# A change to a kernel

A Trainium2 kernel in raw Bass. Each change is traced through the code before it is run; then its result is given, and at the end why.

## The inputs

From the reference program:

~~~python
D_MODEL = 1024
BATCH = 1
SEQ = 1024
DEPTH = 1
HEAD_DIM = 64
BLOCK = 128
A_Q_HEADS = 6
A_KV_HEADS = 2
WINDOW = 128
A_WIDTH = A_Q_HEADS * HEAD_DIM
A_KV_WIDTH = A_KV_HEADS * HEAD_DIM
B_HEADS = 4
B_WIDTH = B_HEADS * HEAD_DIM
DECAY_RANK = 64
ICLR_RANK = 64
GATE_RANK = 128
GN_EPS = 64e-5
C_HEADS = 6
C_WIDTH = C_HEADS * HEAD_DIM
MIX_WIDTH = A_WIDTH + B_WIDTH + C_WIDTH
A_COLS = A_WIDTH + 2 * A_KV_WIDTH
B_COLS = 3 * B_WIDTH + DECAY_RANK + ICLR_RANK + GATE_RANK
C_COLS = 3 * C_WIDTH
IN_COLS = A_COLS + B_COLS + C_COLS
NUM_BUCKETS = 32
MAX_EXACT = NUM_BUCKETS // 2
MAX_DISTANCE = 128
N_EXPERTS = 16
N_GROUPS = 4
EXPERTS_PER_GROUP = N_EXPERTS // N_GROUPS
TOP_K = 2
D_FF_EXPERT = 256
LN_EPS = 1e-5
ALPHA = (2 * DEPTH) ** 0.25
BETA_INIT = (8 * DEPTH) ** -0.25
kernel_name = "hybrid_swa_rwkv7_stickbreak_grouped_moe"
_drawn_inputs = setup_inputs
def setup_inputs(seed: int = 0) -> dict:
    key = jax.random.key(seed)
    ks = iter(jax.random.split(key, 40))
    f32 = jnp.float32
    L = DEPTH
    nrm = lambda shape, s: jax.random.normal(next(ks), shape, f32) * s
    uni = lambda shape, lo, hi: jax.random.uniform(next(ks), shape, f32, lo, hi)
    return {
        "x": nrm((BATCH, SEQ, D_MODEL), 1.0),
        "ln0_g": 1.0 + nrm((D_MODEL,), 0.02),
        "ln0_b": nrm((D_MODEL,), 0.02),
        "w_in": nrm((L, D_MODEL, IN_COLS), D_MODEL ** -0.5),
        "w_out": nrm((L, MIX_WIDTH, D_MODEL), MIX_WIDTH ** -0.5 * BETA_INIT),
        "sinks": nrm((L, A_Q_HEADS), 0.5),
        "rel_bias": nrm((NUM_BUCKETS, A_Q_HEADS), 0.5),
        "shift_mu": uni((L, B_COLS), 0.0, 1.0),
        "decay_w0": uni((L, B_WIDTH), -6.0, -1.0),
        "decay_up": nrm((L, DECAY_RANK, B_WIDTH), 0.5 * DECAY_RANK ** -0.5),
        "iclr_a0": nrm((L, B_WIDTH), 0.1),
        "iclr_up": nrm((L, ICLR_RANK, B_WIDTH), ICLR_RANK ** -0.5),
        "gate_up": nrm((L, GATE_RANK, B_WIDTH), GATE_RANK ** -0.5),
        "k_k": 0.85 + nrm((L, B_WIDTH), 0.05),
        "k_a": 1.0 + nrm((L, B_WIDTH), 0.05),
        "r_k": nrm((L, B_HEADS, HEAD_DIM), 0.1),
        "lnx_g": 1.0 + nrm((L, B_WIDTH), 0.02),
        "lnx_b": nrm((L, B_WIDTH), 0.02),
        "ln1_g": 1.0 + nrm((L, D_MODEL), 0.02),
        "ln1_b": nrm((L, D_MODEL), 0.02),
        "router_w": nrm((D_MODEL, N_EXPERTS), D_MODEL ** -0.5),
        "router_bias": nrm((N_EXPERTS,), 0.01),
        "w_gate": nrm((L, N_EXPERTS, D_MODEL, D_FF_EXPERT), D_MODEL ** -0.5),
        "w_up": nrm((L, N_EXPERTS, D_MODEL, D_FF_EXPERT), D_MODEL ** -0.5),
        "w_down": nrm((L, N_EXPERTS, D_FF_EXPERT, D_MODEL), D_FF_EXPERT ** -0.5 * BETA_INIT),
        "ln2_g": 1.0 + nrm((L, D_MODEL), 0.02),
        "ln2_b": nrm((L, D_MODEL), 0.02),
    }
def setup_inputs(seed=0):
    import zlib
    import numpy as np
    out = dict(_drawn_inputs(seed))
    spreads = {}
    factors = {'sinks': 8.0,
     'decay_up': 3.05,
     'iclr_a0': 2.899,
     'lnx_g': 4.725,
     'lnx_b': 4.782,
     'ln2_g': 2.802,
     'ln2_b': 2.803}
    for name, (base, spread) in spreads.items():
        noise = np.random.default_rng([zlib.crc32(name.encode()), seed]).standard_normal(out[name].shape)
        drawn = base * np.exp(spread * noise) if base else spread * noise
        out[name] = __import__('jax').numpy.asarray(drawn.astype(out[name].dtype))
    for name, factor in factors.items():
        out[name] = (out[name] * factor).astype(out[name].dtype)
    return out
~~~

## The kernel

This version passes the check below. Parts that the changes do not touch are left out, as marked.

~~~python
from contextlib import ExitStack
import numpy as np
import concourse.bass as bass
from concourse import mybir
F32 = mybir.dt.float32
I32 = mybir.dt.int32
F32R = mybir.dt.float32r
U32 = mybir.dt.uint32
ALU = mybir.AluOpType
ACT = mybir.ActivationFunctionType
AX = mybir.AxisListType.X
P = 128
T = 1024
D = 1024
NT, ND = T // P, D // P
HALF = 512
HD = 64
CH = 64
# ... lines 19 to 31 left out
PC = {}
# ... lines 33 to 63 left out
    return np.concatenate([hot, outside], axis=1)
CONST = {}
# ... lines 66 to 76 left out
    return np.concatenate(out, axis=1).astype(np.int32)
N_LEVELS = 5
class Memory:
    def __init__(self, nc, start, end=229344):
        self.nc, self.at, self.end = nc, start, end
    def put(self, name, shape, dtype=F32):
        t = self.nc.alloc_sbuf_tensor_at(name, shape, dtype, offset=self.at)
        size = 4 * int(np.prod(shape[1:]))
        self.at += -(-size // 32) * 32
        assert self.at <= self.end, (name, self.at)
        return t
def bcast(ap, *dims):
    return bass.AP(ap.tensor, ap.offset, [list(ap.ap[0])] + [list(d) for d in dims])
def normalise_input(nc, ctx, x, ln_rows, w_cm, C, params, x_sb, hT, H, mem):
    sem = lambda n: ctx.enter_context(nc.semaphore(n))
    gb = H["gb"]
    stats = mem.put("ln0_stats", [P, NT, 12])
    mv = mem.put("ln0_mv", [P, NT, 2])
    std = mem.put("ln0_std", [P, NT])
    rstd = mem.put("ln0_rstd", [P, NT])
    x_in = [sem(f"x_in{i}") for i in range(NT)]
    const_in = sem("const_in")
    stat, aggr, std_done, rstd_done = sem("ln0_stat"), sem("ln0_aggr"), sem("ln0_std"), sem("ln0_rstd")
    xT_done, hT_done = sem("xT_done"), sem("hT_done")
    xn_done, rows_in, w_in = H["xn_done"], H["rows_in"], H["w_in"]
    const_sb, const_d, par_sb, par_d, mask_sb, mask_d = params
    with ExitStack() as inner:
        bank = [inner.enter_context(nc.psum_tensor(f"xT{d}", [P, HALF], F32)) for d in range(ND)]
        with nc.Block() as block:
            @block.sync
            def _(sp):
                for i in range(NT):
                    sp.dma_start(x_sb[:, i, :], x[i * P:(i + 1) * P, :]).then_inc(x_in[i], 16)
                for t in range(2):
                    sp.dma_start(H["w_ring"][:, t, :], w_cm[t]).then_inc(w_in[t], 16)
            @block.scalar
            def _(act):
                act.dma_start(const_sb[:], const_d).then_inc(const_in, 16)
                act.dma_start(par_sb[:], par_d).then_inc(const_in, 16)
                act.dma_start(mask_sb[:], mask_d).then_inc(const_in, 16)
                for k in range(2):
                    act.dma_start(gb[:, k, :], ln_rows[k:k + 1, :].to_broadcast([P, D])).then_inc(rows_in, 16)
# ... lines 119 to 126 left out
                                       bias=C("ln0_b", d), scale=C("ln0_g", d)).then_inc(hT_done, 1)
            @block.vector
            def _(dve):
                for half in range(2):
                    for i in range(4 * half, 4 * half + 4):
                        dve.wait_ge(x_in[i], 16)
                        for k in range(2):
                            dve.bn_stats(stats[:, i, 6 * k:6 * k + 6],
                                         x_sb[:, i, k * HALF:(k + 1) * HALF]).then_inc(stat, 1)
                        dve.wait_ge(stat, 2 * i + 2)
                        dve.bn_aggr(mv[:, i, :], stats[:, i, :]).then_inc(aggr, 1)
# ... lines 138 to 140 left out
                    for i in range(4 * half, 4 * half + 4):
                        dve.tensor_scalar(x_sb[:, i, :], x_sb[:, i, :], mv[:, i, 0:1], rstd[:, i:i + 1],
                                          ALU.subtract, ALU.mult).then_inc(xn_done, 1)
# ... lines 144 to 159 left out
def project(nc, ctx, w_cm, w_v, up_d, gate_d, qk_dram, h_dram, C, hT, pm, v_tok, R, H, mem):
    sem = lambda n: ctx.enter_context(nc.semaphore(n))
    AR, bt, bh, kh, gT, PT, bonus = (R[n] for n in ("AR", "bt", "bh", "kh", "g", "PT", "bonus"))
    wv_sb = R["wv"]
    w_ring, hb, gb, x_sb = H["w_ring"], H["hb"], H["gb"], H["x_sb"]
# ... lines 165 to 169 left out
    aT = mem.put("iclr", [P, 2, T])
# ... lines 171 to 177 left out
    w_in = H["w_in"]
# ... lines 179 to 183 left out
    stored = [sem("qk_stored0"), sem("qk_stored1")]
# ... lines 185 to 417 left out
def rwkv(nc, ctx, qk_dram, qk, qk_in, C, masks, pm, R, mixT, mem):
    sem = lambda n: ctx.enter_context(nc.semaphore(n))
# ... lines 420 to 426 left out
    X = mem.put("inverse", [P, 2, 4, P])
# ... lines 428 to 434 left out
    z_done, s_done, y_done, y_out = sem("z_done"), sem("s_done"), sem("y_done"), sem("y_out")
# ... lines 436 to 438 left out
        at = kind * 256 + ar * P
# ... lines 440 to 561 left out
                def step(name, st, i):
                    n = i // 2
                    B = bank[3 * st:3 * st + 3]
                    done = kept_act[st]
                    act.wait_ge(made[st], upto(MADE, n, "turn" if name in ("a_tok", "bh_tok") else name))
                    if name == "a_tok":
                        act.copy(XR[:, i, :, 0, :], B[0][:, 0:256].rearrange("p (h d) -> p h d", h=4)).then_inc(done, 1)
                    elif name == "bh_tok":
                        act.copy(bh_tok[:, i, :], B[0][:, 256:512]).then_inc(done, 1)
                    elif name[0] == "X":
                        act.copy(X[:, st, :, :], cols4(B[0][:])).then_inc(done, 1)
                    elif name[0] == "T":
                        act.copy(Tm[:, st, :, :], cols4(B[1][:])).then_inc(done, 1)
                    else:
                        act.copy(GU[:, st, :, :, :].rearrange("p a h d -> p h a d"),
                                 B[1][:].rearrange("p (h a d) -> p h a d", h=4, a=2)).then_inc(done, 1)
# ... lines 578 to 589 left out
                def step(name, st, i):
                    n = i // 2
                    B = bank[3 * st:3 * st + 3]
                    done = kept_dve[st]
                    was_made = lambda x: dve.wait_ge(made[st], upto(MADE, n, x))
                    own = lambda x: dve.wait_ge(done, upto(KEPT_DVE, n, x))
                    if name == "kh_tok":
                        was_made("turn")
                        dve.tensor_copy(kh_tok[:, i, :], B[1][:, 0:256]).then_inc(done, 1)
                    elif name == "v_tok":
                        dve.tensor_copy(v_tok[:, i, :], B[1][:, 256:512]).then_inc(done, 1)
                    elif name == "AV":
                        was_made("AV")
                        dve.tensor_copy(XR[:, i, :, 1, :],
                                        B[1][:, 0:256].rearrange("p (h d) -> p h d", h=4)).then_inc(done, 1)
                    elif name[0] == "A":
                        was_made(name)
                        if name == "A0" and i >= 2:
                            dve.wait_ge(y_done, i - 1)
                        dve.tensor_tensor(Am[:, st, int(name[1]), :], B[int(name[1]) % 3][:], C("chunk_mask"),
                                          ALU.mult).then_inc(done, 1)
                    elif name == "level0":
                        own("A3")
                        dve.tensor_tensor(XT[:, st, :, :], Am[:, st, :, 256:256 + P],
                                          bcast(C("level0"), [0, 4], [1, P]), ALU.mult).then_inc(done, 1)
                    elif name == "XT0":
                        own("level0")
                        dve.tensor_tensor(XT[:, st, :, :], XT[:, st, :, :], bcast(C("ident"), [0, 4], [1, P]),
                                          ALU.add).then_inc(done, 1)
                    elif name[0] == "Y":
                        was_made(name)
                        level = int(name[1]) - 1
                        dve.copy_predicated(XT[:, st, :, :], bcast(masks[:, level * P:(level + 1) * P], [0, 4], [1, P]),
                                            cols4(B[2][:])).then_inc(done, 1)
                    elif name == "RT":
                        was_made("RT")
                        dve.tensor_tensor(RT[:, st, :, :], B[2][:, 0:256].rearrange("p (g t) -> p g t", g=2),
                                          AR[:, :, i, 1, :], ALU.add).then_inc(done, 1)
                    else:
                        was_made("MT")
                        q = int(name[2])
                        cc, g = q // 2, q % 2
                        dve.scalar_tensor_tensor(MT[:, st, q, :], C("ident"), PT[:, g, 2 * i + cc:2 * i + cc + 1],
                                                 B[cc][:, g * P:(g + 1) * P], ALU.mult, ALU.add).then_inc(done, 1)
# ... lines 634 to 641 left out
UNITS = [(h, qg, kb) for h in range(6) for qg in range(2) for kb in range(4 * qg + 3, -1, -1)]
GN_FIRST, GN_EVERY, GN_LAGS = 6, 12, 8
def attend(nc, ctx, w_out_d, w_out, w_out_in, qk_dram, toep_dram, rel_d, hot_d, sinks_d, C, masks, v_tok, mixT, R, qk, qk_in, mem, upper):
    sem = lambda n: ctx.enter_context(nc.semaphore(n))
# ... lines 646 to 649 left out
    sp = mem.put("softplus", [P, ring, HALF])
# ... lines 651 to 660 left out
    late = Memory(nc, start, late_end)
# ... lines 662 to 679 left out
    first = [kb == 4 * qg + 3 for _, qg, kb in UNITS]
# ... lines 681 to 689 left out
        g, half = v // 2, v % 2
# ... lines 691 to 693 left out
    with ExitStack() as inner:
        gb = inner.enter_context(nc.psum_tensor("norm_bank", [P, HALF], F32))
# ... lines 696 to 879 left out
    with ExitStack() as inner:
# ... lines 881 to 883 left out
        blocks = lambda n: (1,) if n == 0 else (0, 1)
        keys = [slice(P, 256) if n == 0 else slice(0, 256) for n in range(NT)]
        with nc.Block() as block:
# ... lines 887 to 953 left out
            def _(dve):
                def row(n, j):
                    return st[:, n % 2, j, 0:6]
# ... lines 957 to 972 left out
                def normalise(n):
# ... lines 974 to 977 left out
                    dve.reciprocal(row(n, 5), row(n, 4)).then_inc(stat2, 1)
# ... lines 979 to 984 left out
                for n in range(NT + 1):
# ... lines 986 to 989 left out
                    if n:
                        dve.wait_ge(o_made, n)
                        dve.tensor_copy(mixT[:, 0:3, (n - 1) * P:n * P],
                                        ob[:, 0:3 * P].rearrange("p (j q) -> p j q", j=3)).then_inc(o_kept, 1)
# ... lines 994 to 1008 stand in the diff
def routing_constants():
    c = np.zeros((1, N_ROUTE), np.float32)
    c[0, 0:16] = np.arange(16)
# ... lines 1012 to 1040 stand in the diff
                                        offset=r_at + 4 * TOP_K * NT * SLOT_BLOCKS)
    big = lambda n: mem.put(n, [P, NT, 16])
    score, sel, selm, t16, oh1, oh2, both, base, rank = (
        big(n) for n in ("score", "sel", "sel_in_group", "t16", "first_choice", "second_choice", "both", "base", "rank"))
    n_e = mem.put("n_e", [P, 16])
    hi = mem.put("hi", [P, NT, 4, 2])
# ... lines 1047 to 1053 stand in the diff
    par_in = sem("route_in")
    m_made, resid, ln_stat, ln_aggr, ln_std, ln_rstd, xn = (sem(f"ln1_{n}") for n in (
        "m", "resid", "stat", "aggr", "std", "rstd", "xn"))
    xT_made, xT_kept, r_made, h1_mul, h1_done = (sem(n) for n in ("rt_xT_made", "rt_xT_kept", "rt_made", "h1_mul", "h1_done"))
    h1_out, ids_done, ids_summed = sem("h1_out"), sem("ids_done"), sem("ids_summed")
    scored, routed, counted, ranked = sem("scored"), sem("routed"), sem("counted"), sem("ranked")
    with ExitStack() as inner:
        mb = [inner.enter_context(nc.psum_tensor(f"m{b}", [P, HALF], F32)) for b in range(4)]
        xb = [inner.enter_context(nc.psum_tensor(f"rx{b}", [P, HALF], F32)) for b in range(2)]
        rbk = inner.enter_context(nc.psum_tensor("router_bank", [P, HALF], F32))
        cb = inner.enter_context(nc.psum_tensor("count_bank", [P, HALF], F32))
        with nc.Block() as block:
            @block.sync
            def _(sp):
                def load_h(i):
                    sp.dma_start(hb[:, i % 2, :], h_dram[i * P:(i + 1) * P, :]).then_inc(h_in[i % 2], 16)
                for i in range(2):
                    load_h(i)
                for k in range(4):
                    sp.dma_start(rows[:, k, :], rows4[k:k + 1, :].to_broadcast([P, D])).then_inc(par_in, 16)
                sp.dma_start(rw[:].rearrange("p k e -> p (k e)"), rw_d).then_inc(par_in, 16)
                sp.dma_start(rb[:], rb_d.to_broadcast([P, 16])).then_inc(par_in, 16)
                sp.dma_start(rc[:], route_d.to_broadcast([P, N_ROUTE])).then_inc(par_in, 16)
                for i in range(2, NT):
                    sp.wait_ge(resid, 2 * (i - 1))
                    load_h(i)
                    sp.wait_ge(h1_done, i - 1)
                    sp.dma_start(h1_dram[(i - 2) * P:(i - 1) * P, :], h1[:, i - 2, :]).then_inc(h1_out, 16)
# ... lines 1082 to 1089 stand in the diff
                def mix(i, between=None):
                    for half in range(2):
                        if half and between is not None:
# ... lines 1093 to 1100 left out
                def turn(i):
# ... lines 1102 to 1156 left out
            def _(dve):
# ... lines 1158 to 1186 left out
                for name in ROUTE_STEPS:
# ... lines 1188 to 1215 left out
                        ins = dve.tensor_tensor(t16[:], bcast(row("group16"), [0, NT], [1, 16]), per_token(gbest), ALU.is_equal)
# ... lines 1217 to 1262 left out
                        ins = dve.tensor_tensor_scan(ends, C("ones")[:, 0:16], blocks, 0.0, ALU.mult, ALU.add)
# ... lines 1264 to 1271 left out
                    elif name in ("sum1", "sum2"):
                        ins = dve.tensor_reduce(m1 if name == "sum1" else m2, t16[:], AX, ALU.add)
                    elif name in ("int1", "int2"):
# ... lines 1275 to 1288 stand in the diff
                        ins = dve.tensor_copy(plan[:], plan_f[0:1, :])
                    elif name == "ids_f":
                        dve.wait_ge(ids_done, 2 * TOP_K)
                        ins = dve.tensor_copy(ids_f[:], ids[:])
# ... lines 1293 to 1301 left out
                    elif name == "in_block":
                        dve.wait_ge(h1_mul, NT)
                        dve.wait_ge(xT_made, NT)
                        ins = dve.tensor_tensor(in_block[:], bcast(row("blocks"), [0, TOP_K * NT], [1, SLOT_BLOCKS]),
                                                bcast(flat(where[:, 0, :, :]), [1, TOP_K * NT], [0, SLOT_BLOCKS]), ALU.is_equal)
# ... lines 1307 to 1313 left out
                        ins = dve.tensor_copy(K["ids"][:, :, 0], summed[:, :, 0])
                    elif name == "slot_ids1":
                        ins = dve.tensor_scalar(K["ids"][:, :, 1], summed[:, :, 1], float(SPARE_ROW), None, ALU.add)
                    ins.then_inc(routed, 1)
                    n += 1
ROUTE_STEPS = ["sel", "hi", "lo", "top", "hi_min", "lo_max", "second", "gsum", "gmax", "g_is", "g_cand", "g_index",
               "in_group", "outside", "selm", "max1", "is1", "cand1", "index1", "hot1",
               "without1", "max2", "is2", "cand2", "index2", "hot2", "both", "s1", "w1", "s2", "w2", "wsum",
               "wrec", "gate1", "gate2", "base0", "base1", "base2", "base3", "base4", "base5", "base6", "base7",
               "base8", "rank", "edges", "blocks", "ends", "starts", "start_slots", "slot", "slot1", "sum1", "int1",
# ... lines 1324 to 1365 stand in the diff
        ab = inner.enter_context(nc.psum_tensor("act_bank", [P, HALF], F32))
        yb = [inner.enter_context(nc.psum_tensor(f"y_bank{b}", [P, HALF], F32)) for b in range(4)]
        with nc.Block() as block:
            @block.sync
# ... lines 1370 to 1385 stand in the diff
            @block.gpsimd
            def _(pool):
                def gather(s, b, uses):
                    wait(pool, xT_made, s - 1)
                    wait(pool, x_in[b], 16 * uses)
                    pool.tensor_copy(idx_x[:, b, :], idx[:, bass.ds(s, 1), :].rearrange("p o two -> p (o two)")).then_inc(idx_x_made, 1)
                    pool.wait_ge(idx_x_made, s + 1)
                    pool.tensor_tensor(turn[:], C("ones")[:, 0:1], C("ones")[:, 0:1], ALU.add)
                    pool.indirect_dma_start(xg[:, b, :], None, h1_dram,
                                            bass.IndirectOffsetOnAxis(ap=idx_x[:, b, 0:1], axis=0)).then_inc(x_in[b], 16)
                def scatter(s, b, uses):
                    wait(pool, y_out[b], 16 * uses)
                    pool.tensor_copy(idx_y[:, b, :], idx[:, bass.ds(s, 1), :].rearrange("p o two -> p (o two)")).then_inc(idx_y_made, 1)
                    pool.wait_ge(idx_y_made, s + 1)
# ... lines 1400 to 1562 stand in the diff
    R = 3
    yg = mem.put("y_rows", [P, R, TOP_K, D])
    f = mem.put("sum", [P, R, D])
    o = mem.put("normed", [P, R, D])
# ... lines 1567 to 1574 left out
    with nc.Block() as block:
        @block.sync
        def _(sp):
            def load(i):
                if i >= R:
                    sp.wait_ge(y2_done, i - R + 1)
                for k in range(TOP_K):
                    sp.dma_start(yg[:, i % R, k, :], y_dram[k * T + i * P:k * T + (i + 1) * P, :]
                                 ).then_inc(y_in[i % R], 16)
# ... lines 1584 to 1594 left out
        def _(act):
            def first(i):
# ... lines 1597 to 1645 left out
def hybrid_decoder(nc, d, out, dbg=None, stop=None):
    h_dram = nc.dram_tensor("h_scratch", [T, D], F32).ap()
    toep_dram = nc.dram_tensor("toeplitz_scratch", [6, P, N_TOEPLITZ], F32).ap()
    h1_dram = nc.dram_tensor("h1_scratch", [T, D], F32).ap()
    y_dram = nc.dram_tensor("y_scratch", [SPARE_ROW + 1, D], F32).ap()
    qk_dram = nc.dram_tensor("qk_scratch", [N_CM - N_B, P, T], F32).ap()
    with ExitStack() as ctx:
# ... lines 1653 to 1656 left out
        def C(name, k=0, n=None):
            if name in CONST:
                at, width = CONST[name]
                return const_sb[:, at:at + width]
            at = PC[name][0] + k
            return par_sb[:, at:at + (n or 1)]
# ... lines 1663 to 1673 left out
        zone = keep.at
        hT = keep.put("hT", [P, ND, T])
        mixT = nc.alloc_sbuf_tensor_at("mixT", [P, ND, T], F32, offset=zone)
        work = keep.at
# ... lines 1678 to 1681 left out
        w_out = nc.alloc_sbuf_tensor_at("w_out", [P, ND, D], F32, offset=work)
        w_out_in = ctx.enter_context(nc.semaphore("w_out_in"))
        qk = nc.alloc_sbuf_tensor_at("qk_ahead", [P, 2, 2, T], F32, offset=spent)
        qk_in = [ctx.enter_context(nc.semaphore(f"qk_in{b}")) for b in range(2)]
        ar_at = spent + 4 * N_B * T
        H = {"x_sb": pm, "w_ring": nc.alloc_sbuf_tensor_at("w_ring", [P, 2, ND * P], F32, offset=work),
             "hb": nc.alloc_sbuf_tensor_at("h_rows", [P, 2, D], F32, offset=ar_at),
             "gb": nc.alloc_sbuf_tensor_at("ln0_rows", [P, 2, D], F32, offset=ar_at + 8 * D)}
        for name in ("xn_done", "rows_in"):
            H[name] = ctx.enter_context(nc.semaphore(name))
        H["w_in"] = [ctx.enter_context(nc.semaphore(f"w_in{b}")) for b in range(2)]
        after_ring = work + 8 * ND * P
        late = Memory(nc, early, zone)
        K = {"h1": late.put("h1", [P, NT, D]), "rows": late.put("ln_rows", [P, 4, D]),
# ... lines 1696 to 1705 stand in the diff
                nc, ctx, d["x"], d["ln_rows"], d["w_cm"], C,
                (const_sb, d["consts"], par_sb, d["params"], mask_sb, d["masks"]), pm, hT, H, Memory(nc, after_ring)),
            "project": lambda: project(nc, ctx, d["w_cm"], d["w_v"], d["up"], d["gate_up"], qk_dram, h_dram, C, hT,
                                       pm, v_tok, R, H, Memory(nc, after_ring)),
            "rwkv": lambda: rwkv(nc, ctx, qk_dram, qk, qk_in, C, mask_sb, pm, R, mixT, Memory(nc, work)),
            "attend": lambda: attend(nc, ctx, d["w_out"], w_out, w_out_in, qk_dram, toep_dram, d["rel_bias"], d["bucket_hot"], d["sinks"], C, mask_sb,
# ... lines 1712 to 1720 stand in the diff
            stage()
            if stop == name:
                break
        if dbg is not None:
            dbg(nc, ctx, dict(hT=hT, pm=pm, ob=mixT[:, 3:5, :], v_tok=v_tok, mixT=mixT, par_sb=par_sb, h_dram=h_dram, qk_dram=qk_dram, h1_dram=h1_dram, **R, **K), out)
def lay_out(v):
# ... lines 1727 to 1734 left out
    for g in range(2):
        for kind in range(3):
            at = 256 * kind + P * g
# ... lines 1738 to 1745 left out
    w_out = np.concatenate([o[HD * (j + 3 * e):HD * (j + 3 * e + 1)] for j in range(3) for e in range(2)] + [o[384:]])
# ... lines 1747 to 1783 left out
~~~

## The check

Each version is built for the chip and then run in the instruction-level simulator with its race detector on. The run must end, and the outputs must be finite and agree with the reference within bounds. A version can fail by a data race, a semaphore race, a deadlock, NaN or inf, wrong values, a read of memory that it has not written, or a refusal by the build. The simulator fills memory that was never written with NaN and refuses most reads of bytes that still belong to an earlier tile.

## Change 1, to the kernel above

~~~diff
--- before.py
+++ after.py
@@ -994,15 +994,16 @@
 N_EXPERTS, N_GROUPS, PER_GROUP, TOP_K, FF = 16, 4, 4, 2, 256
 MAX_BLOCKS = TOP_K * T // P + N_EXPERTS - 1 + 1
 MIN_BLOCKS = TOP_K * T // P
-PLAN_ENDS = MAX_BLOCKS + 1
+PLANNED = MAX_BLOCKS + 1
+PLAN_ENDS = PLANNED + 1
 PLAN = PLAN_ENDS + N_EXPERTS
-EXPERTS_AT = 108672
+EXPERTS_AT = 105600
 W_COLS = 2 * ND * FF + 2 * D
 N_WBUF = 3
 SPARE_ROW = TOP_K * T
-SLOT_BLOCKS = MAX_BLOCKS + 1
+SLOT_BLOCKS = MAX_BLOCKS + 2
 BIG = 1e30
-ROUTE = {"iota16": (0, 16), "group16": (16, 16), "iota4": (32, 4), "edges": (36, 8), "blocks": (48, 33),
+ROUTE = {"iota16": (0, 16), "group16": (16, 16), "iota4": (32, 4), "edges": (36, 8), "blocks": (48, 34),
          "iota16_far": (84, 16), "iota4_far": (100, 4), "places": (104, P)}
 N_ROUTE = 104 + P
 FAR = 100.0
@@ -1012,29 +1013,29 @@
     c[0, 16:32] = np.arange(16) // PER_GROUP
     c[0, 32:36] = np.arange(4)
     c[0, 36:44] = np.arange(8) * P
-    c[0, 48:81] = np.arange(33)
+    c[0, 48:82] = np.arange(34)
     c[0, 84:100] = np.arange(16) + FAR
     c[0, 100:104] = np.arange(4) + FAR
     c[0, 104:] = np.arange(P)
     return c
-def mix_and_route(nc, ctx, wgu_d, wd_d, h_dram, h1_dram, rows4, rw_d, rb_d, route_d, C, mixT, w_out, w_out_in, K, mem):
+def mix_and_route(nc, ctx, wgu_d, wd_d, h_dram, h1_dram, rows4, rw_d, rb_d, route_d, C, mixT, w_out, w_out_in, K, mem, upper):
     sem = lambda n: ctx.enter_context(nc.semaphore(n))
     h1, rows, gates, slots, plan = K["h1"], K["rows"], K["gates"], K["slots"], K["plan"]
     hb_at = mem.at
     hb = mem.put("h_in", [P, 2, D])
     r_at = mem.at
     r = mem.put("residual", [P, 2, D])
-    xT = mem.put("h1_T", [P, ND, P])
+    xT = upper.put("h1_T", [P, ND, P])
     rw = mem.put("router_w", [P, ND, 16])
     rb = mem.put("router_bias", [P, 16])
-    rc = mem.put("route_consts", [P, N_ROUTE])
+    rc = upper.put("route_consts", [P, N_ROUTE])
     stats = mem.put("ln1_stats", [P, 12])
     mv = mem.put("ln1_mv", [P, NT, 2])
     std = mem.put("ln1_std", [P, NT, 2])
     ids = mem.put("token_ids", [P, TOP_K, NT, 2], I32)
-    ids_f = mem.put("ids_f", [P, TOP_K, NT, 2])
-    where_i = mem.put("where_i", [P, 2, TOP_K, NT], I32)
-    where = mem.put("where", [P, 2, TOP_K, NT])
+    ids_f = upper.put("ids_f", [P, TOP_K, NT, 2])
+    where_i = upper.put("where_i", [P, 2, TOP_K, NT], I32)
+    where = upper.put("where", [P, 2, TOP_K, NT])
     at_place = nc.alloc_sbuf_tensor_at("at_place", [P, TOP_K * NT, P], F32, offset=hb_at)
     in_block = nc.alloc_sbuf_tensor_at("in_block", [P, TOP_K * NT, SLOT_BLOCKS], F32, offset=r_at)
     block_ids = nc.alloc_sbuf_tensor_at("block_ids", [P, TOP_K * NT, SLOT_BLOCKS, 2], F32,
@@ -1047,7 +1048,7 @@
     lo = mem.put("lo", [P, NT, 4, 2])
     g4 = mem.put("g4", [P, 3, NT, 4])
     t8 = mem.put("t8", [P, 6, NT])
-    cmp_ = mem.put("block_compare", [P, 32, 16])
+    cmp_ = upper.put("block_compare", [P, PLANNED, 16])
     e16 = mem.put("e16", [P, 4, 16])
     plan_f = mem.put("plan_f", [P, PLAN])
     h_in = [sem("h_in0"), sem("h_in1")]
@@ -1082,8 +1083,7 @@
                 for i in range(NT - 2, NT):
                     sp.wait_ge(h1_done, i + 1)
                     sp.dma_start(h1_dram[i * P:(i + 1) * P, :], h1[:, i, :]).then_inc(h1_out, 16)
-                for e in range(2):
-                    load_expert(sp, e, K, wgu_d, wd_d)
+                load_expert(sp, 0, K, wgu_d, wd_d)
                 sp.wait_ge(h1_out, 16 * NT)
             @block.tensor
             def _(pe):
@@ -1275,14 +1275,14 @@
                         k = int(name[3]) - 1
                         ins = dve.tensor_copy(slots[:, k, :], (m1, m2)[k])
                     elif name == "ended":
-                        ins = dve.tensor_tensor(cmp_[:], bcast(row("blocks")[:, 0:32], [1, 32], [0, 16]),
-                                                bcast(ends, [0, 32], [1, 16]), ALU.is_ge)
+                        ins = dve.tensor_tensor(cmp_[:], bcast(row("blocks")[:, 0:PLANNED], [1, PLANNED], [0, 16]),
+                                                bcast(ends, [0, PLANNED], [1, 16]), ALU.is_ge)
                     elif name == "expert":
-                        ins = dve.tensor_reduce(plan_f[:, 0:32], cmp_[:], AX, ALU.add)
+                        ins = dve.tensor_reduce(plan_f[:, 0:PLANNED], cmp_[:], AX, ALU.add)
                     elif name == "expert_max":
-                        ins = dve.tensor_scalar(plan_f[:, 0:32], plan_f[:, 0:32], float(N_EXPERTS - 1), None, ALU.min)
+                        ins = dve.tensor_scalar(plan_f[:, 0:PLANNED], plan_f[:, 0:PLANNED], float(N_EXPERTS - 1), None, ALU.min)
                     elif name == "total":
-                        ins = dve.tensor_scalar(plan_f[:, MAX_BLOCKS:MAX_BLOCKS + 1], ends[:, 15:16], float(-MIN_BLOCKS), None, ALU.add)
+                        ins = dve.tensor_scalar(plan_f[:, PLANNED:PLANNED + 1], ends[:, 15:16], float(-MIN_BLOCKS), None, ALU.add)
                     elif name == "plan_ends":
                         ins = dve.tensor_copy(plan_f[:, PLAN_ENDS:PLAN], ends)
                     elif name == "plan":
@@ -1324,42 +1324,49 @@
                "slot2", "sum2", "int2", "ids_f", "block", "place", "where", "in_block", "block_ids0", "block_ids1", "at_place",
                "ended", "expert", "expert_max", "total", "plan_ends", "plan", "slot_ids0", "slot_ids1"]
 ROUTED = {name: k + 1 for k, name in enumerate(ROUTE_STEPS)}
-def weight_buffer(e):
-    return 2 * e % N_WBUF
 def load_expert(eng, e, K, wgu_d, wd_d):
-    w = weight_buffer(e)
+    w = e % N_WBUF
     n = 2 * ND * FF
     eng.dma_start(K["experts"][:, w, 0:n], wgu_d[e, :, :]).then_inc(K["experts_in"][w], 16)
     eng.dma_start(K["experts"][:, w, n:n + 2 * D], wd_d[e, :, :]).then_inc(K["experts_in"][w], 16)
-def experts(nc, ctx, h1_dram, y_dram, wgu_d, wd_d, out, C, K, mem):
+def experts(nc, ctx, h1_dram, y_dram, wgu_d, wd_d, out, C, K, mem, upper):
     sem = lambda n: ctx.enter_context(nc.semaphore(n))
-    h1, rows, gates, slots, plan = K["h1"], K["rows"], K["gates"], K["slots"], K["plan"]
-    W = K["experts"]
-    WG = W[:, :, 0:2 * ND * FF].rearrange("p w (k f) -> p w k f", k=ND)
-    WD = W[:, :, 2 * ND * FF:2 * ND * FF + 2 * D].rearrange("p w (k f) -> p w k f", k=2)
-    w_in = K["experts_in"]
-    idx = K["ids"]
+    h1, rows, plan, idx, W, w_in = (K[n] for n in ("h1", "rows", "plan", "ids", "experts", "experts_in"))
+    GROUP = ND * FF
     idx_x = mem.put("gather_ids", [P, 2, 2], I32)
     idx_y = mem.put("scatter_ids", [P, 2, 2], I32)
     turn = mem.put("turn", [P, 1])
     xg = mem.put("slot_rows", [P, 2, D])
-    xT = mem.put("slot_rows_T", [P, ND, P])
+    x_hi, x_lo = (mem.put(f"slot_rows_T_{n}", [P, ND, P], F32R) for n in ("hi", "lo"))
     sg = mem.put("silu_gate", [P, FF])
     ac = mem.put("act", [P, FF])
-    aT = mem.put("act_T", [P, 2, P])
+    a_hi, a_lo = (mem.put(f"act_T_{n}", [P, 2, P], F32R) for n in ("hi", "lo"))
     y = mem.put("slot_out", [P, 2, D])
-    w_ready, stored = sem("weights_ready"), sem("blocks_stored")
+    w_hi, w_lo = (upper.put(f"weights_{n}", [P, W_COLS], F32R) for n in ("hi", "lo"))
+    w_ready, split_done = sem("weights_ready"), sem("blocks_split")
+    hi_made, lo_made = sem("weights_hi"), sem("weights_lo")
     x_in, y_out = ([sem(f"{n}{b}") for b in range(2)] for n in ("xg_in", "y_out"))
     idx_x_made, idx_y_made = sem("idx_x_made"), sem("idx_y_made")
-    gu_made, xT_made, d_made, aT_made = sem("gu_made"), sem("xg_T_made"), sem("down_made"), sem("act_T_made")
-    xT_act, xT_dve, silu_done, act_done, aT_kept = (sem(n) for n in ("xT_kept_act", "xT_kept_dve", "silu_done", "act_done", "act_T_kept"))
+    half_made, gu_made, xT_made, d_made, aT_made = sem("gu_half_made"), sem("gu_made"), sem("xg_T_made"), sem("down_made"), sem("act_T_made")
+    x_hi_made, x_lo_made, silu_done, act_done, a_made = (sem(n) for n in ("x_hi_made", "x_lo_made", "silu_done", "act_done", "act_T_kept"))
     y_act, y_dve = sem("y_kept_act"), sem("y_kept_dve")
-    trips = lambda eng: eng.snap((eng.value_load(plan[0:1, MAX_BLOCKS:MAX_BLOCKS + 1], min_val=0,
-                                                 max_val=MAX_BLOCKS - MIN_BLOCKS) + 1) // 2 + MIN_BLOCKS // 2,
-                                 min_val=MIN_BLOCKS // 2, max_val=MAX_BLOCKS // 2)
+    def trips(eng):
+        more = eng.value_load(plan[0:1, PLANNED:PLANNED + 1], min_val=0, max_val=MAX_BLOCKS - MIN_BLOCKS)
+        return eng.snap((more + 1) // 2 + MIN_BLOCKS // 2, min_val=MIN_BLOCKS // 2, max_val=MAX_BLOCKS // 2)
     def wait(eng, s, value):
         if not isinstance(value, int) or value > 0:
             eng.wait_ge(s, value)
+    def expert(eng, s):
+        return eng.value_load(plan[0:1, bass.ds(s, 1)], min_val=0, max_val=N_EXPERTS - 1)
+    def raw(eng, e, at, n):
+        w = eng.snap(e % N_WBUF, min_val=0, max_val=N_WBUF - 1)
+        return W[:, bass.ds(w, 1), at:at + n].rearrange("p o c -> p (o c)")
+    def run(eng, step, n):
+        for s in range(4):
+            step(s, s % 2, s // 2)
+        with eng.Fori(2, n) as q:
+            for b in range(2):
+                step(2 * q + b, b, q)
     with ExitStack() as inner:
         gub = inner.enter_context(nc.psum_tensor("gu_bank", [P, HALF], F32))
         xb = [inner.enter_context(nc.psum_tensor(f"xg_bank{b}", [P, HALF], F32)) for b in range(2)]
@@ -1370,16 +1377,17 @@
             def _(sp):
                 load = lambda e: load_expert(sp, e, K, wgu_d, wd_d)
                 def signal(e):
-                    sp.wait_ge(w_in[weight_buffer(e)], 32 * (e // N_WBUF + 1))
+                    sp.wait_ge(w_in[e % N_WBUF], 32 * (e // N_WBUF + 1))
                     sp.nop().then_inc(w_ready, 1)
+                signal(0)
                 for b in range(2):
                     sp.wait_ge(x_in[b], 16)
+                load(1)
                 load(2)
-                signal(0)
                 for e in range(N_WBUF, N_EXPERTS):
                     signal(e - N_WBUF + 1)
                     at = PLAN_ENDS + e - N_WBUF
-                    sp.wait_ge(stored, sp.value_load(plan[0:1, at:at + 1], min_val=0, max_val=MAX_BLOCKS) + 1)
+                    sp.wait_ge(split_done, sp.value_load(plan[0:1, at:at + 1], min_val=0, max_val=MAX_BLOCKS) + 1)
                     load(e)
                 for e in range(N_EXPERTS - N_WBUF + 1, N_EXPERTS):
                     signal(e)
@@ -1400,163 +1408,158 @@
                     pool.wait_ge(y_act, s + 1)
                     pool.wait_ge(y_dve, s + 1)
                     wait(pool, y_out[1 - b], 16 * (uses + b))
-                    pool.tensor_tensor(turn[:], C("ones")[:, 0:1], C("ones")[:, 0:1], ALU.add).then_inc(stored, 1)
+                    pool.tensor_tensor(turn[:], C("ones")[:, 0:1], C("ones")[:, 0:1], ALU.add)
                     pool.indirect_dma_start(y_dram, bass.IndirectOffsetOnAxis(ap=idx_y[:, b, 1:2], axis=0),
                                             y[:, b, :], None).then_inc(y_out[b], 16)
-                pool.memset(turn[:], 0).then_inc(stored, 1)
-                n = trips(pool)
+                def step(s, b, q):
+                    gather(s + 2, b, q + 1)
+                    if not isinstance(s, int) or s >= 2:
+                        scatter(s - 2, b, q - 1)
+                    pool.wait_ge(hi_made, 3 * (s + 1))
+                    pool.wait_ge(lo_made, 2 * (s + 1))
+                    e = expert(pool, s)
+                    pool.tensor_tensor(w_lo[:, 2 * GROUP:], raw(pool, e, 2 * GROUP, 2 * D), w_hi[:, 2 * GROUP:].bitcast(F32),
+                                       ALU.subtract).then_inc(split_done, 1)
+                pool.memset(turn[:], 0).then_inc(split_done, 1)
                 gather(0, 0, 0)
                 gather(1, 1, 0)
-                gather(2, 0, 1)
-                def trip(q):
-                    gather(2 * q + 1, 1, q)
-                    scatter(2 * q - 2, 0, q - 1)
-                    gather(2 * q + 2, 0, q + 1)
-                    scatter(2 * q - 1, 1, q - 1)
-                trip(1)
-                with pool.Fori(2, n) as q:
-                    trip(q)
-                scatter(2 * n - 2, 0, n - 1)
-                scatter(2 * n - 1, 1, n - 1)
+                n = trips(pool)
+                run(pool, step, n)
+                for b in range(2):
+                    scatter(2 * n - 2 + b, b, n - 1)
                 for b in range(2):
                     pool.wait_ge(y_out[b], 16 * n)
+                    pool.wait_ge(x_in[b], 16 * (n + 1))
             @block.tensor
             def _(pe):
-                def weights_of(s):
-                    e = pe.value_load(plan[0:1, bass.ds(s, 1)], min_val=0, max_val=N_EXPERTS - 1)
-                    pe.wait_ge(w_ready, e + 1)
-                    return pe.snap((e * 2) % N_WBUF, min_val=0, max_val=N_WBUF - 1)
-                def gate_up(q, b):
-                    s = 2 * q + b
-                    w = weights_of(s)
-                    pe.wait_ge(xT_act, s + 1)
-                    pe.wait_ge(xT_dve, s + 1)
+                def gate_up(s):
+                    pe.wait_ge(x_hi_made, s + 1)
+                    pe.wait_ge(x_lo_made, s + 1)
                     wait(pe, act_done, s)
-                    for k in range(ND):
-                        mm = pe.matmul(gub[:], xT[:, k, :], WG[:, bass.ds(w, 1), k, :].rearrange("p o f -> p (o f)"), start=k == 0, stop=k == ND - 1)
-                    mm.then_inc(gu_made, 1)
-                def turn_x(q, b):
-                    s = 2 * q + b
+                    for half in range(2):
+                        pe.wait_ge(hi_made, 3 * s + half + 1)
+                        pe.wait_ge(lo_made, 2 * s + half + 1)
+                        for k in range(half * ND // 2, (half + 1) * ND // 2):
+                            for x, w in ((x_hi, w_hi), (x_hi, w_lo), (x_lo, w_hi)):
+                                mm = pe.matmul(gub[:], x[:, k, :], w[:, k * HALF:(k + 1) * HALF],
+                                               start=k == 0 and w is w_hi and x is x_hi, stop=k == ND - 1 and x is x_lo)
+                        mm.then_inc(gu_made if half else half_made, 1)
+                def turn_x(s, b, q):
                     pe.wait_ge(x_in[b], 16 * (q + 1))
-                    wait(pe, xT_act, s)
-                    wait(pe, xT_dve, s)
+                    wait(pe, x_hi_made, s)
+                    wait(pe, x_lo_made, s)
                     for k in range(ND):
                         mm = pe.transpose(xb[k // 4][:, (k % 4) * P:(k % 4 + 1) * P], xg[:, b, k * P:(k + 1) * P], C("ident"))
                     mm.then_inc(xT_made, 1)
-                def down(q, b):
-                    s = 2 * q + b
-                    w = weights_of(s)
-                    pe.wait_ge(aT_kept, s + 1)
+                def down(s, b):
+                    pe.wait_ge(hi_made, 3 * (s + 1))
+                    pe.wait_ge(split_done, s + 2)
+                    pe.wait_ge(a_made, 2 * (s + 1))
                     wait(pe, y_act, s - 1)
                     wait(pe, y_dve, s - 1)
                     for half in range(2):
                         for k in range(2):
-                            mm = pe.matmul(yb[2 * b + half][:], aT[:, k, :], WD[:, bass.ds(w, 1), k, half * HALF:(half + 1) * HALF].rearrange("p o f -> p (o f)"),
-                                           start=k == 0, stop=k == 1)
+                            at = 2 * GROUP + k * D + half * HALF
+                            for a, w in ((a_hi, w_hi), (a_hi, w_lo), (a_lo, w_hi)):
+                                mm = pe.matmul(yb[2 * b + half][:], a[:, k, :], w[:, at:at + HALF],
+                                               start=k == 0 and w is w_hi and a is a_hi, stop=k == 1 and a is a_lo)
                     mm.then_inc(d_made, 1)
-                def turn_act(q, b):
-                    s = 2 * q + b
+                def turn_act(s):
                     pe.wait_ge(act_done, s + 1)
-                    wait(pe, aT_kept, s)
+                    wait(pe, a_made, 2 * s)
                     for k in range(2):
                         mm = pe.transpose(ab[:, k * P:(k + 1) * P], ac[:, k * P:(k + 1) * P], C("ident"))
                     mm.then_inc(aT_made, 1)
+                def step(s, b, q):
+                    gate_up(s)
+                    turn_x(s + 1, 1 - b, q + b)
+                    if not isinstance(s, int) or s:
+                        down(s - 1, 1 - b)
+                    turn_act(s)
                 n = trips(pe)
-                turn_x(0, 0)
-                gate_up(0, 0)
-                turn_x(0, 1)
-                turn_act(0, 0)
-                gate_up(0, 1)
-                turn_x(1, 0)
-                down(0, 0)
-                turn_act(0, 1)
-                def trip(q):
-                    gate_up(q, 0)
-                    turn_x(q, 1)
-                    down(q - 1, 1)
-                    turn_act(q, 0)
-                    gate_up(q, 1)
-                    turn_x(q + 1, 0)
-                    down(q, 0)
-                    turn_act(q, 1)
-                trip(1)
-                with pe.Fori(2, n) as q:
-                    trip(q)
-                down(n - 1, 1)
+                turn_x(0, 0, 0)
+                run(pe, step, n)
+                down(2 * n - 1, 1)
             @block.scalar
             def _(act):
-                def keep_xT(s):
+                def high(s, group, e):
+                    at, n = group * GROUP, GROUP if group < 2 else 2 * D
+                    act.wait_ge(w_ready, e + 1)
+                    if group < 2:
+                        wait(act, (half_made, gu_made)[group], s)
+                    else:
+                        wait(act, d_made, s)
+                    act.copy(w_hi[:, at:at + n], raw(act, e, at, n)).then_inc(hi_made, 1)
+                def x_high(s):
                     act.wait_ge(xT_made, s + 1)
                     wait(act, gu_made, s)
-                    act.copy(xT[:, 0:4, :].rearrange("p k t -> p (k t)"), xb[0][:]).then_inc(xT_act, 1)
-                def silu(s):
+                    for b in range(2):
+                        ins = act.copy(x_hi[:, 4 * b:4 * b + 4, :].rearrange("p k t -> p (k t)"), xb[b][:])
+                    ins.then_inc(x_hi_made, 1)
+                def keep_y(s, b, q):
+                    act.wait_ge(d_made, s + 1)
+                    wait(act, y_out[b], 16 * q)
+                    act.copy(y[:, b, 0:HALF], yb[2 * b][:]).then_inc(y_act, 1)
+                def step(s, b, q):
+                    e = expert(act, s + 1)
+                    high(s + 1, 0, e)
                     act.wait_ge(gu_made, s + 1)
                     wait(act, act_done, s)
                     act.activation(sg[:], gub[:, 0:FF], ACT.Silu).then_inc(silu_done, 1)
-                def keep_y(q, b):
-                    s = 2 * q + b
-                    act.wait_ge(d_made, s + 1)
-                    wait(act, y_out[b], 16 * q)
-                    act.copy(y[:, b, 0:HALF], yb[2 * b][:]).then_inc(y_act, 1)
+                    x_high(s + 1)
+                    high(s + 1, 1, e)
+                    if not isinstance(s, int) or s:
+                        keep_y(s - 1, 1 - b, q - 1 + b)
+                    high(s, 2, expert(act, s))
                 n = trips(act)
-                keep_xT(0)
-                silu(0)
-                keep_xT(1)
-                silu(1)
-                keep_xT(2)
-                keep_y(0, 0)
-                def trip(q):
-                    silu(2 * q)
-                    keep_xT(2 * q + 1)
-                    keep_y(q - 1, 1)
-                    silu(2 * q + 1)
-                    keep_xT(2 * q + 2)
-                    keep_y(q, 0)
-                trip(1)
-                with act.Fori(2, n) as q:
-                    trip(q)
-                keep_y(n - 1, 1)
+                x_high(0)
+                e = expert(act, 0)
+                high(0, 0, e)
+                high(0, 1, e)
+                run(act, step, n)
+                keep_y(2 * n - 1, 1, n - 1)
             @block.vector
             def _(dve):
-                def keep_xT(s):
-                    dve.wait_ge(xT_made, s + 1)
-                    wait(dve, gu_made, s)
-                    dve.tensor_copy(xT[:, 4:8, :].rearrange("p k t -> p (k t)"), xb[1][:]).then_inc(xT_dve, 1)
-                def act_mul(s):
+                def low(s, group, e):
+                    at = group * GROUP
+                    dve.wait_ge(hi_made, 3 * s + group + 1)
+                    dve.tensor_tensor(w_lo[:, at:at + GROUP], raw(dve, e, at, GROUP), w_hi[:, at:at + GROUP].bitcast(F32),
+                                      ALU.subtract).then_inc(lo_made, 1)
+                def x_low(s):
+                    dve.wait_ge(x_hi_made, s + 1)
+                    for b in range(2):
+                        part = slice(4 * b, 4 * b + 4)
+                        ins = dve.tensor_tensor(x_lo[:, part, :].rearrange("p k t -> p (k t)"), xb[b][:],
+                                                x_hi[:, part, :].rearrange("p k t -> p (k t)").bitcast(F32), ALU.subtract)
+                    ins.then_inc(x_lo_made, 1)
+                def keep_y(s, b, q):
+                    dve.wait_ge(d_made, s + 1)
+                    wait(dve, y_out[b], 16 * q)
+                    dve.tensor_copy(y[:, b, HALF:], yb[2 * b + 1][:]).then_inc(y_dve, 1)
+                def step(s, b, q):
+                    e = expert(dve, s + 1)
+                    low(s + 1, 0, e)
                     dve.wait_ge(silu_done, s + 1)
                     wait(dve, aT_made, s)
                     dve.tensor_tensor(ac[:], sg[:], gub[:, FF:2 * FF], ALU.mult).then_inc(act_done, 1)
-                def keep_aT(s):
+                    x_low(s + 1)
+                    low(s + 1, 1, e)
+                    if not isinstance(s, int) or s:
+                        keep_y(s - 1, 1 - b, q - 1 + b)
                     dve.wait_ge(aT_made, s + 1)
                     wait(dve, d_made, s)
-                    dve.tensor_copy(aT[:].rearrange("p k t -> p (k t)"), ab[:, 0:2 * P]).then_inc(aT_kept, 1)
-                def keep_y(q, b):
-                    s = 2 * q + b
-                    dve.wait_ge(d_made, s + 1)
-                    wait(dve, y_out[b], 16 * q)
-                    dve.tensor_copy(y[:, b, HALF:], yb[2 * b + 1][:]).then_inc(y_dve, 1)
+                    turned = ab[:, 0:2 * P]
+                    dve.tensor_copy(a_hi[:].rearrange("p k t -> p (k t)"), turned).then_inc(a_made, 1)
+                    dve.wait_ge(a_made, 2 * s + 1)
+                    dve.tensor_tensor(a_lo[:].rearrange("p k t -> p (k t)"), turned,
+                                      a_hi[:].rearrange("p k t -> p (k t)").bitcast(F32), ALU.subtract).then_inc(a_made, 1)
                 n = trips(dve)
-                keep_xT(0)
-                act_mul(0)
-                keep_xT(1)
-                keep_aT(0)
-                act_mul(1)
-                keep_xT(2)
-                keep_y(0, 0)
-                keep_aT(1)
-                def trip(q):
-                    act_mul(2 * q)
-                    keep_xT(2 * q + 1)
-                    keep_y(q - 1, 1)
-                    keep_aT(2 * q)
-                    act_mul(2 * q + 1)
-                    keep_xT(2 * q + 2)
-                    keep_y(q, 0)
-                    keep_aT(2 * q + 1)
-                trip(1)
-                with dve.Fori(2, n) as q:
-                    trip(q)
-                keep_y(n - 1, 1)
+                x_low(0)
+                e = expert(dve, 0)
+                low(0, 0, e)
+                low(0, 1, e)
+                run(dve, step, n)
+                keep_y(2 * n - 1, 1, n - 1)
 def combine(nc, ctx, y_dram, out, K, mem):
     sem = lambda n: ctx.enter_context(nc.semaphore(n))
     h1, rows, gates = K["h1"], K["rows"], K["gates"]
@@ -1696,10 +1699,8 @@
              "gates": late.put("gates", [P, 2, NT]), "slots": late.put("slots", [P, 2, NT], I32),
              "plan": late.put("plan", [1, PLAN], I32), "ids": late.put("slot_ids", [P, SLOT_BLOCKS, 2], I32)}
         first = EXPERTS_AT
-        step = (work + 4 * ND * D - first) // 8 * 4
-        assert late.at < first and first + 4 * W_COLS <= zone and first + 2 * step + 4 * W_COLS <= 229344
-        K["experts"] = bass.AP(nc.alloc_sbuf_tensor_at("expert_weights", [P, (2 * step) // 4 + W_COLS], F32, offset=first), 0,
-                               [[(2 * step) // 4 + W_COLS, P], [step // 4, N_WBUF], [1, W_COLS]])
+        assert late.at < first and first + 4 * W_COLS <= zone
+        K["experts"] = nc.alloc_sbuf_tensor_at("expert_weights", [P, N_WBUF, W_COLS], F32, offset=first)
         K["experts_in"] = [ctx.enter_context(nc.semaphore(f"expert_in{b}")) for b in range(N_WBUF)]
         stages = {
             "normalise": lambda: normalise_input(
@@ -1712,9 +1713,9 @@
                                      v_tok, mixT, R, qk, qk_in, Memory(nc, spent, gate_at), Memory(nc, work + 4 * ND * D)),
             "route": lambda: mix_and_route(nc, ctx, d["w_gate_up"], d["w_down"], h_dram, h1_dram, d["ln_rows"][2:6, :], d["router_w"],
                                            d["router_bias"], d["route"], C, mixT, w_out, w_out_in, K,
-                                           Memory(nc, late.at, first)),
+                                           Memory(nc, late.at, first), Memory(nc, work + 4 * ND * D)),
             "experts": lambda: experts(nc, ctx, h1_dram, y_dram, d["w_gate_up"], d["w_down"], out, C, K,
-                                       Memory(nc, late.at, first)),
+                                       Memory(nc, late.at, first), Memory(nc, first + 4 * N_WBUF * W_COLS)),
             "combine": lambda: combine(nc, ctx, y_dram, out, K, Memory(nc, late.at)),
         }
         for name, stage in stages.items():
~~~

### Trace

1. The hunks in order.
 - Constants: `PLANNED` = 33, `PLAN_ENDS` = 34, `PLAN` = 50, `SLOT_BLOCKS` = 34. `EXPERTS_AT` goes to 105600 and the `blocks` row to 34 values.
 - `mix_and_route`: `h1_T`, `route_consts`, `ids_f`, `where_i`, `where` and `block_compare` move to `upper`. Only expert 0 is loaded there. The plan steps take 33 columns.
 - `load_expert`: the buffer is `e % N_WBUF`.
 - `experts`, allocations: `x_hi`/`x_lo`, `a_hi`/`a_lo`, `w_hi`/`w_lo` in F32R. New semaphores: `split_done`, `hi_made`, `lo_made`, `half_made`, `x_hi_made`, `x_lo_made`, `a_made`.
 - `experts`, queues: Pool, PE, ACT and DVE are rewritten around `step(s, b, q)` and `run`.
 - `hybrid_decoder`: three contiguous weight buffers, and new `Memory` arguments.

2. Plan sizes. `step(s)` on ACT and DVE calls `expert(eng, s + 1)`. The last s is 2n-1 with n at most 16, so index 32 is read. `PLANNED` = 33 covers 0..32. Pool's `gather(s + 2, ...)` reads `idx` at 33, and `SLOT_BLOCKS` = 34 covers it. `total` goes to column 33 and `plan_ends` to 34..49. The `blocks` row is 48..81, below `iota16_far` at 84. These agree.

3. Space. `W_COLS` = 2·8·256 + 2048 = 6144, so one buffer is 24576 B and three are 73728 B. They occupy 105600..179328. `w_hi` takes 179328..203904 and `w_lo` 203904..228480, below 229344. The lower region depends on `late.at`, whose start is left out, so that total cannot be formed.

4. Weight loads. Expert 0 lies below `zone` by the assert. SP waits for both first gathers on `x_in` before `load(1)` and `load(2)`. `signal(0)` waits for 32 on `w_in[0]`, which is both of its DMAs. `raw` uses the same `e % N_WBUF`. Expert 3 waits on `split_done` before it reuses buffer 0, so that release must really mean that block s has finished reading. Steps 6 and 7 test this.

5. Matmul flags. In `gate_up`, `start` is true only for k = 0 with `x_hi`, `w_hi`, and `stop` only for k = 7 with `x_lo`. Group 0 covers columns 0..2047, which is k = 0..3, so `half` matches the groups. Each `yb` bank is its own accumulation of two k and three products. The matmul operands are all F32R. The Trainium skill allows 512 fp32 output columns for one bank, and each output is exactly that.

6. `hi_made` is counted by hand. ACT is the only incrementer. The prelude runs `high(0, 0, e)` → 1 and `high(0, 1, e)` → 2. In `step(0)`, `high(s + 1, 0, e)` comes first → 3 for (1,0). Then come Silu, `x_high(1)` and `high(s + 1, 1, e)` → 4 for (1,1). Last is `high(s, 2, expert(act, s))` → 5 for (0,2). `step(1)` gives (2,0) = 6, (2,1) = 7, (1,2) = 8. A middle trip, s = 6, gives (7,0) = 21, (7,1) = 22, (6,2) = 23. In general (s,2) is increment 3s+5, while 3s+3 is (s+1,0).

7. Which waits assume the order (s,0), (s,1), (s,2)? Pool's `step` has `pool.wait_ge(hi_made, 3 * (s + 1))`, then `pool.wait_ge(lo_made, 2 * (s + 1))`, then `pool.tensor_tensor(w_lo[:, 2 * GROUP:], raw(...), w_hi[:, 2 * GROUP:].bitcast(F32), ALU.subtract)`. For s = 0 it waits for 3, which is (1,0), while it reads group 2 of `w_hi`, produced at 5. Does the other wait cover it? `lo_made` ≥ 2 is met by `low(0, 0)` and `low(0, 1)`, which need `hi_made` 1 and 2 only.

8. Do Pool's earlier lines in the step cover it? `gather(2, 0, 1)` waits `xT_made` ≥ 1, which is `turn_x(0)`, and `x_in[0]` ≥ 16. `scatter` is skipped for s = 0. Neither follows `high(0, 2)`. ACT, after increment 3, still has to wait for `gu_made` ≥ 1, run Silu, wait for `xT_made` ≥ 2, make two copies of `xb`, and copy (1,1) before it reaches `high(0, 2)`. Pool is therefore free several instructions too early. ACT writes `w_hi[:, 4096:6144]` later, with no semaphore between that write and Pool's read. The last trip, s = 2n-1, has the same shape: 6n is awaited and 6n+2 is needed.

9. The consequence for the raw buffer: `split_done` is incremented by that same Pool instruction. SP may thus reload an expert buffer while `high(s, 2)` has still to read it, a second unordered pair.

10. Do the other waits fail too? `low(s, 0, e)` waits 3s+1. For s = 1 that is 4, which is (1,1), later than the needed (1,0). `low(1, 1)` waits 5, later than needed. `gate_up(1)` waits 4 and then 5, again later than needed. `down(0)` waits only 3 but follows `gate_up(1)` on PE, which waited for 5, which is (0,2). So only Pool is too early.

11. Do the stricter waits deadlock? DVE in `step(0)` needs 4 before the multiply that raises `act_done`. ACT reaches 4 after `gu_made` 1 and `xT_made` 2. `turn_x(1)` on PE needs `x_hi_made` ≥ 1 and `x_lo_made` ≥ 1, both from the preludes. `high(0, 2)` needs `d_made` ≥ 0 and the `w_ready` count that `high(0, 0)` already waited for. For s = 1, `keep_y(0)` needs `down(0)`, which needs `a_made` 2 from DVE's step 0 and `split_done` 2 from Pool's step 0. No cycle appears.

12. The tail: each x slot receives n + 1 gathers, and Pool waits `16 * (n + 1)`; `y_out` is waited to 16n. Both counts match.

13. Weighing. Pool reads the down-projection part of `w_hi` at count 3 while its writer is increment 5, on every schedule and from block 0. Whether those bytes hold older stage data or nothing, the ACT write and the Pool read of one SBUF range are unordered, with the writer coming later. A report of an unwritten read, or NaN, is the alternative face of the same fault. The release of the raw buffer is the second fault. The forecast is a data race on `w_hi[:, 2 * GROUP:]` between ACT and Pool.

Verdict before the run: it fails with a data race (chance of passing: 4 in 100).

### Result

The version read memory that it had not written, or went out of bounds.

~~~text
RuntimeError: Attempt to read data for sbuf tensor weights_hi_6511 (id: 122) accessed memory that's potentially conflicting with
  - w_out_68 (line 1685, 
~~~

## Trying a fix

Steps 6 to 8 found this: `weights_hi` in the message is `w_hi`; at `hi_made` 3 Pool reads group 2, written at 5, likely over bytes still held by `w_out`. Pool must await 3s+5. The final `down(2n-1)` follows no `gate_up(2n)`, so its count is mended too.

~~~diff
--- before.py
+++ after.py
@@ -1416,5 +1416,5 @@
                     if not isinstance(s, int) or s >= 2:
                         scatter(s - 2, b, q - 1)
-                    pool.wait_ge(hi_made, 3 * (s + 1))
+                    pool.wait_ge(hi_made, 3 * s + 5)
                     pool.wait_ge(lo_made, 2 * (s + 1))
                     e = expert(pool, s)
@@ -1453,5 +1453,5 @@
                     mm.then_inc(xT_made, 1)
                 def down(s, b):
-                    pe.wait_ge(hi_made, 3 * (s + 1))
+                    pe.wait_ge(hi_made, 3 * s + 5)
                     pe.wait_ge(split_done, s + 2)
                     pe.wait_ge(a_made, 2 * (s + 1))
~~~

Count 3s+5 is `high(s, 2)` itself, so Pool's read and the release through `split_done` follow it. The last wait is 6n+2, exactly ACT's total. `high(s, 2)` needs only `down(s-1)` and earlier Pool steps, so no new cycle appears with every expert used. An empty expert between two used ones would hold `w_ready` behind the current split, before and after the patch; these inputs make that unlikely. Chance of passing: 83 in 100.

The patched version passed the check.

The pass confirms the Pool line, which cures the fault and adds no needless order. The `down` hunk, untested alone, was not needed: `a_made` 4n follows `low(2n, 1)`, which waits for 6n+2. "needs only `down(s-1)` and earlier Pool steps" is false: ACT first waits for `w_ready` and `xT_made`. An empty expert 14 alone would not stall; the other cases remain to mend in SP's loads. Not run on a chip.

## Why change 1 failed

The deciding rule is in the code: a count on a shared semaphore names an increment by ACT's order. Before the change no `w_hi` existed; PE read the raw buffers behind `w_ready`. The old assert puts `w_out`'s end at 198784 or above, past group 2's start at 195712.

The page "Trainium Architecture — The Big Picture" of the Trainium skill says that engines synchronize only through semaphores, so a chip could also subtract stale bytes and give a wrong `w_lo`; not run.

The trace in hindsight. Steps 6 to 8 found the cause; step 13 chose the wrong face of it, "The forecast is a data race on `w_hi[:, 2 * GROUP:]` between ACT and Pool", and ranked the refused read as an alternative. The statement of the check says that most reads of bytes still belonging to an earlier tile are refused, and at s = 0 no write of group 2 has been awaited.

Step 3 stopped at the 229344 limit and did not ask whose bytes lie under `w_hi`; the old assert, with 108672, and the sizes of `hT` and `w_out` give the overlap.

Step 10 argues for `down(0)` by `gate_up(1)`, which leaves the tail `down(2 * n - 1, 1)` uncovered, as no later `gate_up` runs. The wait on `a_made` covered it all along.

Step 11 found no cycle but did not trace `w_ready` past an empty expert. With expert e-1 empty between two used ones, for e up to 14, `signal(e)` waits behind the split of the block whose `high(s, 2)` stands behind it on ACT.

Step 9's early release of the raw buffer is real; the patched version lacks it, since Pool now follows `high(s, 2)`. The trace missed a third pair: from s = 1, Pool's write of group 2 of `w_lo` was not ordered after the reads by `down(s - 1)`. Count 3s+5 orders it, since `high(s, 2)` waits for `d_made` s.

To carry over. When several parts of a buffer signal through one counting semaphore, list the producer's increments in its issue order and compare each consumer's count with the one it needs, counting what its other waits already imply. When a consumer comes too early on its first trip, check which older tile owns those bytes, since the read itself may be refused.
